# A change to a kernel

A Trainium2 kernel in raw Bass. Each change is traced through the code before it is run; then its result is given, and at the end why.

## The inputs

From the reference program:

~~~python
D_MODEL = 1024
BATCH = 1
SEQ = 256
DEPTH = 2
GRID_W = 64
CTX_LEN = 256
NORM_EPS = 1e-6
ROPE_THETA = 10000.0
Q_BLOCK = 128
GDN_HEADS = 8
GDN_DK = 64
GDN_DV = 64
GDN_CONV = 5
GDN_CHUNK = 64
GDN_QK_W = GDN_HEADS * GDN_DK
GDN_V_W = GDN_HEADS * GDN_DV
MLA_HEADS = 8
MLA_NOPE = 64
MLA_ROPE = 32
MLA_V = 64
MLA_Q_LORA = 256
MLA_KV_LORA = 128
NA_HEADS = 8
NA_DIM = 64
NA_WIN_H = 8
NA_WIN_W = 16
NA_W = NA_HEADS * NA_DIM
GQA_HEADS = 8
GQA_KV_HEADS = 2
GQA_DIM = 64
D_FF = -(-(8 * D_MODEL) // (3 * 256)) * 256
EVEN_SPLITS = (2 * GDN_QK_W + GDN_V_W, GDN_V_W, 2 * GDN_HEADS, 2 * GDN_HEADS, MLA_Q_LORA, MLA_KV_LORA, MLA_ROPE)
ODD_SPLITS = (NA_W, NA_W, NA_W, GQA_HEADS * GQA_DIM, GQA_KV_HEADS * GQA_DIM, GQA_KV_HEADS * GQA_DIM)
IN_EVEN = sum(EVEN_SPLITS)
IN_ODD = sum(ODD_SPLITS)
MIX_EVEN = GDN_V_W + MLA_HEADS * MLA_V
MIX_ODD = NA_W + GQA_HEADS * GQA_DIM
N_EVEN = (DEPTH + 1) // 2
N_ODD = DEPTH // 2
HEAD_DIM = 64
ATTN_WIDTH = D_MODEL // 2
KV_HEADS = 2
def setup_inputs(seed=0):
    out = dict(first_inputs(seed))
    for name, value in second_inputs(seed + 1).items():
        if name != "x":
            out[name + "_2"] = value
    return out
def setup_inputs(seed=0):
    import zlib
    import numpy as np
    out = dict(_drawn_inputs(seed))
    spreads = {}
    factors = {'mla_q_norm': 4.703,
     'mla_kv_norm': 2.98,
     'na_rpb': 12.351,
     'gqa_q_norm': 4.458,
     'gqa_k_norm': 4.477,
     'conv_ln_b_2': 4.665,
     'gdn_out_norm': 2.921}
    for name, (base, spread) in spreads.items():
        noise = np.random.default_rng([zlib.crc32(name.encode()), seed]).standard_normal(out[name].shape)
        drawn = base * np.exp(spread * noise) if base else spread * noise
        out[name] = jnp.asarray(drawn.astype(out[name].dtype))
    for name, factor in factors.items():
        out[name] = (out[name] * factor).astype(out[name].dtype)
    return out
~~~

## The kernel

This version passes the check below. Parts that the changes do not touch are left out, as marked.

~~~python
from contextlib import ExitStack
import concourse.bass as bass
from concourse import mybir
import numpy as np
F32 = mybir.dt.float32
I32 = mybir.dt.int32
ALU = mybir.AluOpType
ACT = mybir.ActivationFunctionType
AX = mybir.AxisListType.X
P = 128
D = 1024
KT = D // P
S = 256
T2 = 2 * S
GRID = 64
FF = 2816
# ... lines 17 to 20 left out
HEADS = 8
# ... lines 22 to 29 left out
EVEN_ODD = [0, 2, 4, 6, 1, 3, 5, 7]
# ... lines 31 to 36 left out
def pack_tiles(w, tiles, rows=None):
    rows = np.arange(w.shape[0]) if rows is None else rows
# ... lines 39 to 51 left out
def weight_blocks(x):
# ... lines 53 to 62 left out
    for i in range(2):
        if i == 1:
# ... lines 65 to 71 left out
            rows = np.concatenate([np.arange(512)] + [np.array(t) for t in paired(512)])
# ... lines 73 to 75 left out
    for i in range(2):
# ... lines 77 to 91 left out
        rows = np.concatenate([np.array(t) for t in paired(0)] + [np.arange(512, 1024)])
# ... lines 93 to 112 left out
def constant_parts():
# ... lines 114 to 123 left out
    for d in range(2):
        for lv in range(6):
            b = 1 << lv
            lo, hi = (i, j) if d == 0 else (j, i)
# ... lines 128 to 162 left out
VECTOR_SIZES = {
    "cond": 16, "b_mod": 96, "g_pre_mix": 16, "g_post_mix": 16, "g_pre_ffn": 16, "g_post_ffn": 16,
    "gdn_conv": 60, "gdn_out_norm": 1, "mla_q_norm": 2, "mla_kv_norm": 1, "gqa_q_norm": 1, "gqa_k_norm": 1,
    "norm_mix_pre": 16, "conv_dw": 2 * 2 * CONV, "conv_b": 4, "conv_ln_g": 4, "conv_ln_b": 4, "pool_scale": 4,
    "norm_mix_post": 16, "norm_mlp_pre": 16, "norm_mlp_post": 16,
}
def vector_parts(x):
# ... lines 170 to 183 left out
    for n in ("norm_mix_pre", "conv_b", "conv_ln_g", "conv_ln_b", "pool_scale", "norm_mix_post", "norm_mlp_pre", "norm_mlp_post"):
        v[n] = cols(x[n + "_2"])
    return v
class Counter:
    def __init__(self, sem):
        self.sem, self.n = sem, 0
    def reserve(self, k):
        b = self.n
        self.n += k
        return b
def need(eng, deps):
    for sig, count in deps:
        if count > 0:
            eng.wait_ge(sig.sem, count)
class Plan:
    ENGINES = ("sync", "gpsimd", "scalar", "vector", "tensor")
    def __init__(self, nc, ctx, const_at, vector_at, n_blocks):
# ... lines 201 to 205 left out
        self.const = self.sbuf("constants", sum(n for _, n in const_at.values()))
        self.vec = self.sbuf("vector_params", sum(n for _, n in vector_at.values()))
        self.ring = self.sbuf("weight_ring", RING * CB * P).rearrange("p (r n) -> p r n", r=RING)
        self.psum = ctx.enter_context(nc.psum_tensor("banks", [P, 8, 512], F32))
        self.chunk_arrived = [self.counter(f"chunk_arrived_{i}") for i in range(RING)]
# ... lines 211 to 213 left out
        self.steps = {"vector": self.counter("vector_order"), "scalar": self.counter("scalar_order")}
    def sbuf(self, name, n, dt=F32):
        return self.ctx.enter_context(self.nc.sbuf_tensor(name, [P, n], dt))[:, :]
    def counter(self, name):
        if name not in self.counters:
            self.counters[name] = Counter(self.ctx.enter_context(self.nc.semaphore(name)))
        return self.counters[name]
    def c(self, name):
        at, n = self.const_at[name]
        return self.const[:, at:at + n]
# ... lines 224 to 226 left out
    def bank(self, n, width=512):
        return self.psum[:, n, 0:width]
# ... lines 229 to 240 left out
            self.seen_chunk = c
    def add(self, **programs):
        self.programs.append(programs)
    def in_turn(self, eng, name):
        sig = self.steps[name]
        def step(ins):
            sig.n += 1
            ins.then_inc(sig.sem, 1)
# ... lines 249 to 255 stand in the diff
    after = []
    for m in range(n_m):
        e = out[who(m)]
# ... lines 259 to 264 stand in the diff
            if m >= nb:
                need(pe, [after[m - nb]])
            lo, hi = rows(m) if rows else (0, P)
            for k in range(n_k):
                if m == 0 and k_ready:
                    need(pe, k_ready(k))
                K.arrived(pe, first[m] + k)
                mm = pe.matmul(K.psum[lo:hi, banks[m % nb], 0:T], K.block(first[m] + k)[:, lo:hi], rhs(k), start=(k == 0), stop=(k == n_k - 1))
            mm.then_inc(made.sem, 1)
    def taker(mine):
        def program(eng):
            for m in range(n_m):
# ... lines 277 to 285 stand in the diff
    return list(last.values())
def token_stage(K, n_k, width, lhs, n_t, evac, deps, banks=(0, 1, 2, 3)):
    made, out = K.counter("products"), K.counter("taken_out_by_scalar")
    b, e = made.reserve(1), out.reserve(n_t)
    n = -(-width // P)
    first = K.next_blocks(n_k * n, (made, b + 1))
    def tensor(pe):
        need(pe, deps)
        for k in range(n_k):
            K.arrived(pe, first + k * n)
            for t in range(n_t):
                mm = pe.matmul(K.bank(banks[t], width), lhs(k, t), K.block(first + k * n, n)[:, 0:width], start=(k == 0), stop=(k == n_k - 1))
        mm.then_inc(made.sem, 1)
    def scalar(act):
        act.wait_ge(made.sem, b + 1)
        for t in range(n_t):
# ... lines 302 to 317 stand in the diff
                    act.wait_ge(summed.sem, su + i - K.n_square + 1)
                act.activation(K.square[:, i % K.n_square, 0:T], src, ACT.Square).then_inc(squared.sem, 1)
                i += 1
            act.wait_ge(summed.sem, su + i)
            if g >= 2:
# ... lines 323 to 328 stand in the diff
                pe.wait_ge(rooted.sem, ro + g - 1)
            for t in range(len(tiles)):
                pe.wait_ge(squared.sem, sq + i + 1)
                pe.matmul(K.bank(4 + g % 2, T), lhs, K.square[:, i % K.n_square, 0:T], start=(t == 0), stop=(t == len(tiles) - 1)).then_inc(summed.sem, 1)
                i += 1
    def vector(dve):
        step = K.in_turn(dve, "vector")
        for g in range(len(groups)):
            dve.wait_ge(rooted.sem, ro + g + 1)
            r = K.inverse[:, g % 2, 0:T]
            step(dve.reciprocal(r, K.root[:, g % 2, 0:T]))
# ... lines 340 to 346 stand in the diff
    def apply(dve, g, r, emit):
        for k in range(KT):
            for hf in halves:
# ... lines 350 to 356 stand in the diff
        for k in range(KT):
            act.wait_ge(applied.sem, ap + k + 1)
            for hf in halves:
                o = hf * S - lo
                ins = act.activation(out[:, k, o:o + S], out[:, k, o:o + S], ACT.Identity, bias=shift(k, hf))
            ins.then_inc(shifted.sem, 1)
    K.add(scalar=scalar)
    return (lambda k: [(shifted, b + k + 1)]), [(shifted, b + KT)]
# ... lines 365 to 380 stand in the diff
        self.banks = product_bank, turned_bank
        self.sig = [K.counter(x) for x in ("mod_product", "mod_kept", "mod_turned", "mod_added")]
        self.at = [x.reserve(1) for x in self.sig]
        self.first = K.next_blocks(4 * KT, (self.sig[0], self.at[0] + 1))
        self.row = K.root[:, self.at[0] % 2, :]
    def after(self, i):
        return [(self.sig[i], self.at[i] + 1)]
    def product(self, pe):
        need(pe, self.K.silu_ready)
        for k in range(KT):
            self.K.arrived(pe, self.first + 4 * k)
            mm = pe.matmul(self.K.bank(self.banks[0]), self.silu[:, k, :], self.K.block(self.first + 4 * k, 4), start=(k == 0), stop=(k == KT - 1))
        mm.then_inc(self.sig[0].sem, 1)
    def keep(self, act):
        if self.at[2] >= 2:
            act.wait_ge(self.sig[2].sem, self.at[2] - 1)
        need(act, self.after(0))
        act.activation(self.row, self.K.bank(self.banks[0]), ACT.Copy).then_inc(self.sig[1].sem, 1)
    def turn(self, pe):
        need(pe, self.after(1))
        for j in range(4):
            mm = pe.transpose(self.K.bank(self.banks[1])[:, j * P:j * P + P], self.row[:, j * P:j * P + P], self.K.c("ident"))
        mm.then_inc(self.sig[2].sem, 1)
    def add(self, dve):
        need(dve, self.after(2))
        bias = self.K.v("b_mod").rearrange("p (l m) -> p l m", l=2)[:, self.layer, 4 * self.n:4 * self.n + 4]
        two = self.K.bank(self.banks[1]).rearrange("p (j c x) -> p j c x", j=4, c=2)[:, :, :, 0]
        dve.tensor_tensor(out=self.mod[:, self.layer, 4 * self.n:4 * self.n + 4, :], in0=two, in1=bc(bias, 2, 2), op=ALU.add).then_inc(self.sig[3].sem, 1)
def modulation_stage(K, chunks):
    def tensor(pe):
        for i, c in enumerate(chunks):
            if i >= 2:
                need(pe, chunks[i - 2].after(1))
            c.product(pe)
            if i:
                if i >= 3:
                    need(pe, chunks[i - 3].after(3))
                chunks[i - 1].turn(pe)
        need(pe, chunks[-3].after(3))
# ... lines 420 to 426 left out
    K.add(tensor=tensor, scalar=scalar, vector=vector)
    return chunks[-1].after(3)
def gain_stage(K, deps, todo):
    sig = K.counter("gains")
    b = sig.reserve(1)
    def vector(dve):
        need(dve, deps)
        todo(dve, K.in_turn(dve, "vector")).then_inc(sig.sem, 1)
    K.add(vector=vector)
    return [(sig, b + 1)]
def attention_stage(K, units, length, n_q, scale, q, k, values, bias, out, deps, buf, place="ident"):
    nk = length // P
    scored, maxed, probed, turned, turned_out, weighed, normed = (K.counter(n) for n in ("scores", "maxima", "probabilities", "turned", "turned_out", "weighed", "normalised"))
    n = units * n_q
    sc, mx, pr, tu, to = (s.reserve(n) for s in (scored, maxed, probed, turned, turned_out))
    we, no = weighed.reserve(units), normed.reserve(units)
    prob, probT, small, rec = buf
    def tensor(pe):
        need(pe, deps)
        def score(i):
# ... lines 447 to 449 left out
            ps = K.bank(i % 2, length)
            b = bias(u, t) if bias else None
            mm = pe.matmul(ps, q(u, t), k(u), start=True, stop=b is None)
            if b is not None:
                w = b.shape[-1]
                mm = pe.matmul(ps[:, length - w:length], K.c(place), b, start=False, stop=True)
# ... lines 456 to 477 left out
    def scalar(act):
        for i in range(n + 1):
            if i < n:
# ... lines 481 to 483 left out
                act.activation(prob[:, i % 2, 0:length], K.bank(i % 2, length), ACT.Exp, bias=small[:, 2 + i % 2:3 + i % 2], scale=scale).then_inc(probed.sem, 1)
            if i >= 1:
# ... lines 486 to 490 left out
                act.activation(probT[:, u % 2, 0:nk, t * P:t * P + P], K.bank(2 + j % 2, length).rearrange("p (k n) -> p k n", k=nk), ACT.Copy).then_inc(turned_out.sem, 1)
    def vector(dve):
        step = K.in_turn(dve, "vector")
        def normalise(u):
            dve.wait_ge(weighed.sem, we + u + 1)
            p = 64 * (u % 2)
            ps = K.bank(4 + u % 2, n_q * P)
            step(dve.reciprocal(rec[p:p + 64, 0:n_q * P], ps[64 - p:128 - p, :]))
            dve.tensor_tensor(out=out(u), in0=ps[p:p + 64, :], in1=rec[p:p + 64, 0:n_q * P], op=ALU.mult).then_inc(normed.sem, 1)
        for i in range(n + 4):
            if i < n:
# ... lines 502 to 505 left out
                dve.tensor_scalar(small[:, 2 + i % 2:3 + i % 2], small[:, i % 2:i % 2 + 1], -scale, None, ALU.mult).then_inc(maxed.sem, 1)
            if i >= 4 and (i - 4) % n_q == n_q - 1:
                normalise((i - 4) // n_q)
    K.add(tensor=tensor, scalar=scalar, vector=vector)
    return [(normed, no + units)]
def rope_stage(K, items, rot, T, deps, tmp):
    turned, done = K.counter("rotated"), K.counter("roped")
    n = len(items)
    b, e = turned.reserve(n), done.reserve(n)
    def tensor(pe):
        need(pe, deps)
        for i, (x, lo, hi, *_) in enumerate(items):
            if i >= 2:
                pe.wait_ge(done.sem, e + i - 1)
            pe.matmul(K.psum[lo:hi, 4 + i % 2, 0:T], rot[lo:hi, lo:hi], x, start=True, stop=True).then_inc(turned.sem, 1)
    def vector(dve):
        step = K.in_turn(dve, "vector")
        need(dve, deps)
        for i, (x, lo, hi, cos, sin, out) in enumerate(items):
            dve.wait_ge(turned.sem, b + i + 1)
            dve.tensor_tensor(out=tmp[lo:hi, 0, 0:T], in0=K.psum[lo:hi, 4 + i % 2, 0:T], in1=sin, op=ALU.mult)
            step(dve.tensor_tensor(out=tmp[lo:hi, 1, 0:T], in0=x, in1=cos, op=ALU.mult))
            ins = dve.tensor_tensor(out=out, in0=tmp[lo:hi, 0, 0:T], in1=tmp[lo:hi, 1, 0:T], op=ALU.add)
            ins.then_inc(done.sem, 1)
            if i < n - 1:
# ... lines 531 to 537 stand in the diff
    for f in range(n_f):
        first += [K.next_blocks(KT, (made, b + 2 * f + 1)), K.next_blocks(KT, (made, b + 2 * f + 2))]
    def tensor(pe):
        need(pe, deps)
        for i in range(2 * n_f):
            if i >= 4:
                pe.wait_ge(mixed.sem, h + i // 2 - 1)
            for k in range(KT):
                if i == 0:
                    need(pe, k_ready(k))
                K.arrived(pe, first[i] + k)
                mm = pe.matmul(K.bank(i % 4, T), K.block(first[i] + k), u[:, k, 0:T], start=(k == 0), stop=(k == KT - 1))
            mm.then_inc(made.sem, 1)
    def scalar(act):
        for f in range(n_f):
            act.wait_ge(made.sem, b + 2 * f + 1)
            if f >= 2:
                act.wait_ge(mixed.sem, h + f - 1)
            act.activation(tmp[:, f % 2, 0:T], K.bank(2 * f % 4, T), ACT.Silu).then_inc(gated.sem, 1)
    def vector(dve):
        for f in range(n_f):
            dve.wait_ge(gated.sem, g + f + 1)
# ... lines 560 to 568 stand in the diff
    def get(self, *shape):
        n = int(np.prod(shape))
        for r in self.regions:
            if r[1] + n <= r[0].shape[-1]:
                ap = r[0][:, r[1]:r[1] + n]
                r[1] += n
                if len(shape) == 1:
                    return ap
                names = "abcd"[:len(shape)]
                return ap.rearrange(f"p ({' '.join(names)}) -> p {' '.join(names)}", **{x: y for x, y in zip(names, shape)})
        raise ValueError(f"no room for {shape}: {[(r[0].shape, r[1]) for r in self.regions]}")
def bc(ap, axis, n):
    ap = ap.unsqueeze(axis)
    return ap.to_broadcast([n if i == axis else s for i, s in enumerate(ap.shape)])
def gate_stage(K, u, rows2, kpe, G, deps, k_ready):
    made, out, at_act, at_dve, done = (K.counter(n) for n in ("gate_products", "gate_out", "gate_scalar", "gate_vector", "gates_ready"))
    b, o = made.reserve(3), out.reserve(1)
    sa, sv, rd = at_act.reserve(5), at_dve.reserve(3), done.reserve(1)
    first = K.next_blocks(KT, (made, b + 2))
    x, mag, ex, lg, g, beta, ea, gc, egc, ekd, gl_raw, gl, diff = (G[n] for n in ("x", "mag", "ex", "lg", "g", "beta", "ea", "gc", "egc", "ekd", "gl_raw", "gl", "diff"))
    sums = K.bank(3, 256)
    def tensor(pe):
# ... lines 591 to 596 left out
        for k in range(KT):
            mm = pe.matmul(K.psum[64:96, 0, :], K.block(first + k)[:, 64:96], u[:, k, :], start=(k == 0), stop=(k == KT - 1))
        mm.then_inc(made.sem, 1)
        pe.wait_ge(at_dve.sem, sv + 2)
        for d in range(2):
            pe.matmul(sums[:, 32 * d:32 * d + 32].rearrange("p (t h) -> p t h", t=4), K.c("upto")[:, P * d:P * d + P], g[:, :, 8 * d:8 * d + 8], start=True, stop=True)
        pe.matmul(sums[:, 64:128], K.c("halves"), g.rearrange("p t h -> p (t h)"), start=True, stop=True)
        for j in range(2):
            mm = pe.matmul(sums[:, 128 + 64 * j:192 + 64 * j], K.c("chunk")[:, P * j:P * j + P], g.rearrange("p t h -> p (t h)"), start=True, stop=True)
        mm.then_inc(made.sem, 1)
    ab = K.psum[:, 4:8, 0:32]
    def vector(dve):
        step = K.in_turn(dve, "vector")
# ... lines 610 to 612 left out
        step(dve.scalar_tensor_tensor(out=g, in0=x, scalar=0.0, in1=lg, op0=ALU.max, op1=ALU.add))
        dve.scalar_tensor_tensor(out=g, in0=g, scalar=-1.0, in1=bc(ea, 1, 4), op0=ALU.mult, op1=ALU.mult).then_inc(at_dve.sem, 1)
        dve.wait_ge(made.sem, b + 3)
        step(dve.tensor_copy(gc.rearrange("p d t h -> p (d t h)"), sums[:, 0:64]))
        dve.tensor_tensor(out=diff, in0=sums[:, 64:128].rearrange("p (t d h) -> p d t h", t=4, d=2), in1=gc, op=ALU.subtract).then_inc(at_dve.sem, 1)
# ... lines 618 to 621 left out
    def scalar(act):
        step = K.in_turn(act, "scalar")
        act.wait_ge(made.sem, b + 2)
        act.activation(kpe[64:96, :], K.psum[64:96, 0, :], ACT.Copy).then_inc(out.sem, 1)
        act.activation(ea, rows2[:, 0:16], ACT.Exp).then_inc(at_act.sem, 1)
        act.wait_ge(at_dve.sem, sv + 1)
        act.activation(beta, ab[:, :, 16:32], ACT.Sigmoid).then_inc(at_act.sem, 1)
        step(act.activation(mag, x, ACT.Abs))
        act.activation(ex, mag, ACT.Exp, scale=-1.0).then_inc(at_act.sem, 1)
# ... lines 631 to 634 left out
        act.activation(egc.rearrange("p d t h -> p (d t h)"), sums[:, 0:64], ACT.Exp)
        act.activation(ekd, diff, ACT.Exp)
        act.activation(gl_raw.rearrange("p j t h -> p (j t h)"), sums[:, 128:256], ACT.Exp).then_inc(at_act.sem, 1)
    K.add(tensor=tensor, vector=vector, scalar=scalar)
    return [(out, o + 1), (done, rd + 1), (at_act, sa + 5)]
def turn_stage(K, src, dst, deps):
    turned, out = K.counter("turned_tiles"), K.counter("turned_tiles_out")
    b, e = turned.reserve(4), out.reserve(4)
    def tensor(pe):
        need(pe, deps)
        for t in range(4):
            if t >= 2:
                pe.wait_ge(out.sem, e + t - 1)
            for m in range(4):
                mm = pe.transpose(K.bank(6 + t % 2)[:, m * P:m * P + P], src[:, m, t * P:t * P + P], K.c("ident"))
            mm.then_inc(turned.sem, 1)
    def scalar(act):
        for t in range(4):
            act.wait_ge(turned.sem, b + t + 1)
            act.activation(dst[:, t, :], K.bank(6 + t % 2), ACT.Copy).then_inc(out.sem, 1)
    K.add(tensor=tensor, scalar=scalar)
    return [(out, e + 4)]
def delta_unit(K, B, G, d, t, fill, adds, deps):
    names = ("d_rowsum", "d_erow", "d_diff", "d_decay", "d_kb", "d_kbT", "d_kbT_out", "d_raw", "d_mats", "d_mask", "d_prod", "d_prod_out", "d_pair", "d_grown", "d_uw", "d_uw_out", "d_vp", "d_new", "d_su", "d_state", "d_o", "d_o_out", "d_ug")
    sg = {n: K.counter(n) for n in names}
# ... lines 660 to 674 left out
    def hit(eng, name, k=1):
        eng.wait_ge(sg[name].sem, at[name] + k)
# ... lines 677 to 759 left out
    def scalar(act):
# ... lines 761 to 767 left out
        act.activation(kbT.rearrange("p i n -> p (i n)"), K.bank(2), ACT.Copy).then_inc(sg["d_kbT_out"].sem, 1)
        if fill[2]:
            fill[2].keep(act)
        for lv in range(1, 6):
            for gr in range(2):
                hit(act, "d_prod", 2 * lv + gr + 1)
                act.activation(A[:, 4 * gr:4 * gr + 4, :], four(gr), ACT.Copy).then_inc(sg["d_prod_out"].sem, 1)
        hit(act, "d_uw")
        act.activation(U, K.bank(0), ACT.Copy)
        act.activation(W.rearrange("p i n -> p (i n)"), K.bank(1), ACT.Copy).then_inc(sg["d_uw_out"].sem, 1)
        if fill[3]:
            fill[3].keep(act)
    def vector(dve):
        step = K.in_turn(dve, "vector")
# ... lines 782 to 792 left out
        rows = two(0)
# ... lines 794 to 804 left out
        step(dve.tensor_tensor(out=E, in0=E, in1=bc(upto, 1, 8), op=ALU.mult))
        hit(dve, "d_raw")
        dve.tensor_tensor(out=QK, in0=two(6), in1=E, op=ALU.mult)
        step(dve.tensor_tensor(out=C, in0=two(4), in1=E, op=ALU.mult))
# ... lines 809 to 835 left out
        for n, j in enumerate(order):
# ... lines 837 to 839 left out
            dve.tensor_tensor(out=nat(new[c]), in0=nat(U[c]), in1=K.psum[c, 2:4, 0:256].rearrange("p q (i n) -> p q i n", i=4), op=ALU.subtract).then_inc(sg["d_new"].sem, 1)
# ... lines 841 to 850 left out
    K.add(tensor=tensor, scalar=scalar, vector=vector)
    return [(sg["d_o_out"], at["d_o_out"] + 1), (sg["d_uw_out"], at["d_uw_out"] + 1)]
def even_mixer(K, R, u, deps, k_ready, mod_pieces):
    T = T2
# ... lines 855 to 860 left out
    G = R.gate
# ... lines 862 to 883 left out
    def scalar(act):
        act.wait_ge(clear.sem, cb + 1)
        for m in range(17):
            if m < 12:
# ... lines 888 to 890 left out
                act.activation(pads[m % 2][:, :, 2:2 + S], K.bank(m % 4).rearrange("p (s n) -> p s n", s=2), ACT.Copy).then_inc(padded.sem, 1)
# ... lines 892 to 898 left out
        step = K.in_turn(dve, "vector")
# ... lines 900 to 910 left out
    K.add(tensor=tensor, scalar=scalar, vector=vector, gpsimd=gpsimd)
# ... lines 912 to 921 left out
    _, _, unit_ready = scale_stage(K, [[qkvT[:, g, :]] for g in range(8)], T, K.c("halves"), 1.0, unit, ready_qkv + lora)
    ga = Area(R.u, R.y, R.arena[:, 10240:], R.m[:, 2048:])
    B = {"mats": [ga.get(8, P) for _ in range(5)], "ktok": ga.get(4, 512), "vtok": ga.get(4, 512)}
# ... lines 925 to 942 left out
    K.add(gpsimd=clear_states)
    ready = r1 + r2 + [(zero, z + 1)] + ready_g
    seen = set()
    carried = None
    for d, t in ((0, 0), (1, 1), (0, 1), (1, 0), (0, 2), (1, 3), (0, 3), (1, 2)):
        own = [mod_pieces.pop(0)(*banks) if mod_pieces else None for banks in ((3, 3), (2, 6), (7, 7))]
        ready = delta_unit(K, B, G, d, t, [carried] + own, t in seen, ready)
# ... lines 950 to 952 left out
    O = B["O"]
    def gated(dve, g, r, emit):
        step = K.in_turn(dve, "vector")
        step(dve.scalar_tensor_tensor(out=O[:, g, :], in0=O[:, g, :], scalar=K.v("gdn_out_norm"), in1=r, op0=ALU.mult, op1=ALU.mult))
        emit(dve.tensor_tensor(out=O[:, g, :], in0=O[:, g, :], in1=gate[:, g, :], op=ALU.mult))
    _, _, gdn_ready = scale_stage(K, [[O[:, g, :]] for g in range(4)], T, K.c("halves"), 1.0 / 64, gated, ready)
    def normed(x, gain):
        def apply(dve, g, r, emit):
# ... lines 961 to 964 left out
    _, _, rq = scale_stage(K, [[qd[:, 0, :], qd[:, 1, :]]], T, K.c("ones"), 1.0 / 256, normed([qd[:, 0, :], qd[:, 1, :]], K.v("mla_q_norm")), gdn_ready)
    _, _, rk = scale_stage(K, [[kvd[:, 0, :]]], T, K.c("ones"), 1.0 / 128, normed([kvd[:, 0, :]], K.v("mla_kv_norm")), rq)
# ... lines 967 to 971 left out
    tmp = ma.get(2, T)
    filled, fb = K.counter("ones_filled"), None
    fb = filled.reserve(1)
    K.add(gpsimd=lambda pool: (need(pool, rk), pool.memset(values, 1.0).then_inc(filled.sem, 1)))
# ... lines 976 to 986 left out
    lat = slice(S, T2)
# ... lines 988 to 990 left out
    spread, sb = K.counter("rotary_key_spread"), None
    sb = spread.reserve(1)
    K.add(vector=lambda dve: (need(dve, rr), dve.tensor_copy(k[64:96], bc(kpe[64:96, :], 1, 8)).then_inc(spread.sem, 1)))
    ready = rr + [(spread, sb + 1)] + mv + mk
    for c0, length in ((S, T2), (0, S)):
        ready = attention_stage(K, HEADS, length, 2, 96 ** -0.5,
# ... lines 997 to 1002 left out
def odd_mixer(K, R, u, deps, k_ready, table_ready):
# ... lines 1004 to 1007 left out
    tmp = area.get(2, T2)
    lat = slice(S, T2)
# ... lines 1010 to 1015 left out
    K.add(gpsimd=fill)
# ... lines 1017 to 1031 left out
    def head_norm(x, gain):
        def apply(dve, g, rs, emit):
            emit(dve.scalar_tensor_tensor(out=x(g), in0=x(g), scalar=K.v(gain), in1=rs, op0=ALU.mult, op1=ALU.mult))
        return apply
    _, _, r = scale_stage(K, [[gq[:, g, :]] for g in range(4)], S, K.c("halves"), 1.0 / 64, head_norm(lambda g: gq[:, g, :], "gqa_q_norm"), r)
    _, _, r = scale_stage(K, [[gk[:, 0, :]]], T2, K.c("halves"), 1.0 / 64, head_norm(lambda g: gk[:, 0, :], "gqa_k_norm"), r)
# ... lines 1038 to 1048 left out
def bias_load(K, R, rpb, deps):
    loaded = K.counter("bias_loaded")
    lb = loaded.reserve(16 * 4 * HEADS)
    def gpsimd(pool):
        need(pool, deps)
        for r in range(4):
            for h in range(HEADS):
                src = bass.AP(rpb.tensor, rpb.offset + (h * 15 + 7 - r) * 31 + 15 - 63, [[1, 64], [31, 4], [1, 64]])
                pool.dma_start(R.table[64 * (r % 2):64 * (r % 2) + 64, h, r // 2, :].rearrange("p (a b) -> p a b", a=4), src).then_inc(loaded.sem, 16)
    K.add(gpsimd=gpsimd)
    return [(loaded, lb + 16 * 4 * HEADS)]
def bias_window(K, R, deps):
    done = K.counter("bias_ready")
    db = done.reserve(1)
    def vector(dve):
        need(dve, deps)
        step = K.in_turn(dve, "vector")
        flat = R.table.rearrange("p h t (r c) -> p (h t r) c", c=64)
        step(dve.scalar_tensor_tensor(out=flat, in0=flat, scalar=8.0, in1=bc(K.c("window"), 1, 64), op0=ALU.mult, op1=ALU.mult))
        dve.tensor_tensor(out=flat, in0=flat, in1=bc(K.c("outside"), 1, 64), op=ALU.add).then_inc(done.sem, 1)
    K.add(vector=vector)
    return [(done, db + 1)]
def position_tables(K, R, deps):
    a, b = K.counter("angles"), K.counter("sines")
    ab, sb = a.reserve(1), b.reserve(1)
# ... lines 1074 to 1080 left out
        step = K.in_turn(dve, "vector")
# ... lines 1082 to 1088 left out
    def scalar(act):
# ... lines 1090 to 1092 left out
        act.activation(R.dsa_cos, quarter, ACT.Sin, bias=K.c("half_pi"), scale=-1.0).then_inc(b.sem, 1)
    K.add(vector=vector, scalar=scalar)
    return [(b, sb + 1)]
def sparse_mixer(K, R, layer, u, deps, k_ready):
# ... lines 1097 to 1103 left out
    tmp = area.get(2, S)
# ... lines 1105 to 1108 left out
    sums = [area.get(2, 16 + S) for _ in range(4)]
# ... lines 1110 to 1119 left out
    K.add(gpsimd=clear)
# ... lines 1121 to 1138 left out
    def convolve(dve):
        need(dve, r_conv)
        step = K.in_turn(dve, "vector")
        step(dve.tensor_tensor(out=cpad[:, :, CONV - 1:], in0=ga, in1=gs, op=ALU.mult))
# ... lines 1143 to 1152 left out
        for n, s in enumerate(sums):
            w = 1 << n
            lo = 2 * w - 1
# ... lines 1156 to 1158 left out
        for n, s in enumerate(sums):
            rows, m = slice(64 * (n % 2), 64 * (n % 2) + 64), n // 2
# ... lines 1161 to 1163 left out
    K.add(vector=convolve)
    mean, centred = K.counter("channel_means"), K.counter("centred")
    mb, xb = mean.reserve(1), centred.reserve(1)
    def mean_product(pe):
        pe.wait_ge(conv.sem, cd + 1)
        for m in range(2):
            mm = pe.matmul(K.bank(6, S), K.c("ones"), acc[:, m, :], start=(m == 0), stop=(m == 1))
# ... lines 1171 to 1176 left out
    K.add(tensor=mean_product, vector=centre)
    tokens = lambda k, t: u[:, k, t * P:t * P + P]
    def value(e, t, ps):
        e.activation(values[:, t, 0, 0:64], ps[:, 0:64], ACT.Copy)
        return e.activation(values[:, t, 1, 64:128], ps[:, 64:128], ACT.Copy)
    r = token_stage(K, KT, P, tokens, 2, value, r)
    r = token_stage(K, KT, 16, tokens, 2, lambda e, t, ps: e.activation(wi[:, t, :], ps, ACT.Copy, scale=1.0 / 32), r)
    def scaled(dve, g, rs, emit):
        for m in range(2):
            ins = dve.tensor_tensor(out=xc[:, m, :], in0=xc[:, m, :], in1=rs, op=ALU.mult)
        emit(ins)
    _, _, rc = scale_stage(K, [[xc[:, 0, :], xc[:, 1, :]]], S, K.c("ones"), 1.0 / 256, scaled, [(centred, xb + 1)], eps="ln_eps")
    act_done = K.counter("conv_activated")
    ad = act_done.reserve(1)
    def activate(act, after=rc):
        need(act, after)
        for m in range(2):
            ins = act.activation(xc[:, m, :], xc[:, m, :], ACT.Silu, bias=col("conv_ln_b", m), scale=col("conv_ln_g", m))
        ins.then_inc(act_done.sem, 1)
    K.add(scalar=activate)
    mix = R.mix2
    items = [(x, 0, P, R.dsa_cos, R.dsa_sin, x) for x in [q[:, i, :] for i in range(4)] + [kk[:, 0, :]] + [qi[:, i, :] for i in range(8)] + [ki[:, 0, :]]]
    rr = rope_stage(K, items, K.c("rot_dsa"), S, r + rc + R.positions_ready, tmp)
    dots, relued, added, masked = (K.counter(n) for n in ("index_dots", "index_relu", "index_added", "index_masked"))
    db, rb, ab, kb = dots.reserve(32), relued.reserve(32), added.reserve(32), masked.reserve(1)
# ... lines 1202 to 1210 left out
    def relus(act):
        for i in range(32):
            act.wait_ge(dots.sem, db + i + 1)
            if i >= 2:
                act.wait_ge(added.sem, ab + i - 1)
            act.activation(relu[:, i % 2, :], K.bank(i % 2, S), ACT.Relu).then_inc(relued.sem, 1)
    def select(dve):
        need(dve, rr)
        step = K.in_turn(dve, "vector")
        for t in range(2):
            for h in range(16):
                i = 16 * t + h
                dve.wait_ge(relued.sem, rb + i + 1)
                if h:
                    dve.wait_ge(added.sem, ab + i)
# ... lines 1226 to 1228 left out
                ins.then_inc(added.sem, 1)
            dve.wait_ge(added.sem, ab + 16 * t + 16)
            step(dve.tensor_tensor(out=work, in0=work, in1=causal[:, t, :], op=ALU.add))
            for _ in range(TOPK // 8):
# ... lines 1233 to 1237 left out
    K.add(tensor=dot_products, scalar=relus, vector=select)
    rc = matmul_stage(K, 2, 2, lambda k: xc[:, k, :], S, lambda e, m, ps: e.activation(mix[:, 4 + m, :], ps, ACT.Copy), [(act_done, ad + 1), (relued, rb + 32)] + rc)
    for g in range(2):
        rc = matmul_stage(K, 1, 1, lambda k, g=g: z[:, g, :], S, lambda e, m, ps, g=g: e.activation(mix[:, 6 + g, :], ps, ACT.Copy, scale=col("pool_scale", g)), rc + [(conv, cd + 2)])
    ra = attention_stage(K, HEADS, S, 2, 64 ** -0.5,
                         lambda h, t: q[64 * (h % 2):64 * (h % 2) + 64, h // 2, t * P:t * P + P],
                         lambda h: kk[64 * (h % 2):64 * (h % 2) + 64, 0, :], lambda h, kt: values[:, kt, h % 2, :],
                         lambda h, t: mask[:, t, :], lambda h: mix[64 * (h % 2):64 * (h % 2) + 64, h // 2, :], [(masked, kb + 1)] + rr + rc, buf)
    return ra + rc
class Regions:
    pass
def program(nc, weights, const, vectors, x, p_in, rows, rpb, positions, out, const_at, vector_at, n_blocks):
    with ExitStack() as ctx:
        K = Plan(nc, ctx, const_at, vector_at, n_blocks)
        R = Regions()
        h = K.sbuf("residual", KT * T2).rearrange("p (k n) -> p k n", k=KT)
        R.u, R.y, R.m = K.sbuf("normed", KT * T2), K.sbuf("branch", KT * T2), K.sbuf("mix", KT * T2)
        u, y, R.mix = (a.rearrange("p (k n) -> p k n", k=KT) for a in (R.u, R.y, R.m))
        R.arena = K.sbuf("arena", 10820 + 4096)
# ... lines 1257 to 1262 stand in the diff
        gains = K.sbuf("gains", 2 * 4 * 16).rearrange("p (l s k c) -> p l s k c", l=2, s=4, k=KT)
        silu = K.sbuf("silu_cond", KT * P).rearrange("p (k n) -> p k n", k=KT)
        R.rows = K.sbuf("decay_rows", 32)
        R.positions = K.sbuf("position_row", S, I32)
        gate = K.sbuf("gates", 64 * 11 + 16 + 128 + 64)
        ga = Area(gate)
        R.gate = {n: ga.get(4, 16) for n in ("x", "mag", "ex", "lg", "g", "beta")}
        R.gate["ea"] = ga.get(16)
        R.gate |= {n: ga.get(2, 4, 8) for n in ("gc", "egc", "ekd", "diff")}
        R.gate |= {"gl_raw": ga.get(2, 4, 16), "gl": ga.get(2, 8, 4)}
        loaded = K.counter("inputs_loaded")
        silued = K.counter("condition")
        lb = loaded.reserve(16 * 6)
        def load(act):
            for dst, src in ((K.const, const), (K.vec, vectors), (h.rearrange("p k n -> p (k n)"), x), (R.rows, rows.to_broadcast([P, 32])), (R.positions, positions.to_broadcast([P, S]))):
                act.dma_start(dst, src).then_inc(loaded.sem, 16)
        have = [(loaded, 16 * 5)]
        sb = silued.reserve(1)
# ... lines 1281 to 1286 left out
        K.add(scalar=load)
        K.add(scalar=condition)
        K.silu_ready = [(silued, sb + 1)]
        def gain_products(layer, slots):
            def todo(dve, step):
                for s in slots:
                    name, part = (("g_pre_mix", 1), ("g_post_mix", 2), ("g_pre_ffn", 4), ("g_post_ffn", 5))[s]
                    m = mod[:, layer, 8 * part:8 * part + 8, :]
                    g = bc(K.v(name)[:, 8 * layer:8 * layer + 8], 2, 2)
                    if s % 2 == 0:
                        step(dve.tensor_scalar(gains[:, layer, s], m, 1.0, None, ALU.add))
                        ins = dve.tensor_tensor(out=gains[:, layer, s], in0=gains[:, layer, s], in1=g, op=ALU.mult)
                    else:
                        ins = dve.tensor_tensor(out=gains[:, layer, s], in0=m, in1=g, op=ALU.mult)
                return ins
            return todo
        def gain(layer, s):
            return lambda k, hf: gains[:, layer, s, k, hf:hf + 1]
        def shift(layer, part):
            return lambda k, hf: mod[:, layer, 8 * part + k, hf:hf + 1]
        r = modulation_stage(K, [Modulation(K, 0, n, silu, mod, 4 + n % 2, 6 + n % 2) for n in range(4)])
        r = gain_stage(K, r + have, gain_products(0, (0,)))
        kr, r = modulated_norm(K, h, T2, 0, gain(0, 0), shift(0, 0), u, r)
        pieces = [lambda a, b, i=i, n=n: Modulation(K, i, n, silu, mod, a, b) for i, n in [(0, n) for n in range(4, 12)] + [(1, n) for n in range(12)]]
        r = even_mixer(K, R, u, r[:0], kr, pieces)
# ... lines 1312 to 1331 stand in the diff
                R.table = R.m.rearrange("p (h t n) -> p h t n", h=HEADS, t=2)
                table_loaded = bias_load(K, R, rpb, r)
# ... lines 1334 to 1343 stand in the diff
        pb = p_ready.reserve(16)
        r0 = r
        def load_p(act):
            need(act, r0)
            act.dma_start(pT, p_in).then_inc(p_ready.sem, 16)
        K.add(scalar=load_p)
        u2 = R.u[:, 0:KT * S].rearrange("p (k n) -> p k n", k=KT)
        y2 = R.y[:, 0:KT * S].rearrange("p (k n) -> p k n", k=KT)
        R.mix2 = R.m[:, 0:KT * S].rearrange("p (k n) -> p k n", k=KT)
# ... lines 1353 to 1363 stand in the diff
            base = made.n
            r = matmul_stage(K, FF2 // P, KT, lambda k: u2[:, k, :], S, lambda e, m, ps: e.activation(hidden[:, m, :], ps, ACT.Relu), [], k_ready=kr)
            qb = sqd.reserve(FF2 // P)
            def squares(dve, base=base, hidden=hidden):
                for m in range(FF2 // P):
                    dve.wait_ge(made.sem, base + m + 1)
# ... lines 1370 to 1381 stand in the diff
        def store(sp):
            need(sp, final)
            sp.dma_start(out, lat).then_inc(stored.sem, 16)
            sp.wait_ge(stored.sem, 16)
        assert K.taken == n_blocks, (K.taken, n_blocks)
        block = ctx.enter_context(nc.Block())
        @block.sync
        def _(sp):
# ... lines 1390 to 1395 left out
        def _(pool):
# ... lines 1397 to 1400 left out
        def _(act):
# ... lines 1402 to 1405 left out
        def _(dve):
# ... lines 1407 to 1410 left out
        def _(pe):
# ... lines 1412 to 1414 left out
def kernel(**inputs):
# ... lines 1416 to 1430 left out
    xT = np.ascontiguousarray(tokens.T.reshape(KT, P, T2).transpose(1, 0, 2)).reshape(P, KT * T2)
    pT = np.ascontiguousarray(x["p_2"][:, 0].reshape(2, S, 2, P).transpose(3, 0, 2, 1))
    rows = np.concatenate([x["gdn_a_log"][0][:, EVEN_ODD].reshape(1, 16), x["gdn_dt_bias"][0][:, EVEN_ODD].reshape(1, 16)], 1)
    arrays = {"weights": weights, "const": const, "vectors": vectors, "tokens": xT, "ple": pT, "rows": np.ascontiguousarray(rows),
# ... lines 1435 to 1441 left out
    return np.ascontiguousarray(o.transpose(2, 1, 0)).reshape(1, S, D)
~~~

## The check

Each version is built for the chip and then run in the instruction-level simulator with its race detector on. The run must end, and the outputs must be finite and agree with the reference within bounds. A version can fail by a data race, a semaphore race, a deadlock, NaN or inf, wrong values, a read of memory that it has not written, or a refusal by the build. The simulator fills memory that was never written with NaN and refuses most reads of bytes that still belong to an earlier tile.

## Change 1, to the kernel above

~~~diff
--- before.py
+++ after.py
@@ -249,7 +249,7 @@
             eng.wait_ge(sig.sem, sig.n)
             return ins
         return step
-def matmul_stage(K, n_m, n_k, rhs, T, evac, deps, who=None, k_ready=None, rows=None, name="product", banks=(0, 1, 2, 3)):
+def matmul_stage(K, n_m, n_k, rhs, T, evac, deps, who=None, k_ready=None, rows=None, banks=(0, 1, 2, 3), squares=False):
     who = who or (lambda m: "scalar")
     made, out = K.counter("products"), {e: K.counter(f"taken_out_by_{e}") for e in ("scalar", "vector")}
     b = made.reserve(n_m)
@@ -259,6 +259,19 @@
         after.append((e, e.reserve(1) + 1))
     first = [K.next_blocks(n_k, (made, b + m + 1)) for m in range(n_m)]
     nb = len(banks)
+    added = K.counter("squares_added")
+    sb = added.reserve(n_m - 1) if squares else 0
+    scalar_out = out["scalar"]
+    def sum_squares(dve):
+        for m in range(1, n_m):
+            dve.wait_ge(scalar_out.sem, after[m][1])
+            if m > 1:
+                dve.wait_ge(added.sem, sb + m - 1)
+            dve.tensor_tensor(out=K.sums[:, 0:T], in0=K.sums[:, 0:T], in1=K.square[:, m % 2, 0:T], op=ALU.add).then_inc(added.sem, 1)
+    def square(act, m, ps):
+        if m >= 3:
+            act.wait_ge(added.sem, sb + m - 2)
+        return act.activation(K.square[:, m % 2, 0:T] if m else K.sums[:, 0:T], ps, ACT.Square)
     def tensor(pe):
         need(pe, deps)
         for m in range(n_m):
@@ -277,9 +290,14 @@
                 if who(m) == mine:
                     lo, hi = rows(m) if rows else (0, P)
                     eng.wait_ge(made.sem, b + m + 1)
-                    evac(eng, m, K.psum[lo:hi, banks[m % nb], 0:T]).then_inc(out[mine].sem, 1)
+                    ins = evac(eng, m, K.psum[lo:hi, banks[m % nb], 0:T])
+                    if squares:
+                        ins = square(eng, m, K.psum[lo:hi, banks[m % nb], 0:T])
+                    ins.then_inc(out[mine].sem, 1)
         return program
-    K.add(tensor=tensor, scalar=taker("scalar"), vector=taker("vector"))
+    K.add(tensor=tensor, scalar=taker("scalar"), vector=sum_squares if squares else taker("vector"))
+    if squares:
+        return [after[-1], (added, sb + n_m - 1)]
     last = {}
     for sig, count in after:
         last[sig.sem.name if hasattr(sig.sem, "name") else id(sig)] = (sig, count)
@@ -302,16 +320,16 @@
             evac(act, t, K.bank(banks[t], width)).then_inc(out.sem, 1)
     K.add(tensor=tensor, scalar=scalar)
     return [(out, e + n_t)]
-def scale_stage(K, groups, T, lhs, scale, apply, deps, eps="eps", n_apply=None, src_ready=None):
+def scale_stage(K, groups, T, lhs, scale, apply, deps, eps="eps", n_apply=None, src_ready=None, sums=None):
     squared, summed, rooted, applied = (K.counter(n) for n in ("squared", "summed", "rooted", "applied"))
-    n = sum(len(g) for g in groups)
-    sq, su, ro = squared.reserve(n), summed.reserve(n), rooted.reserve(len(groups))
+    n = 1 if sums is not None else sum(len(g) for g in groups)
+    sq, su, ro = squared.reserve(n if sums is None else 0), summed.reserve(n), rooted.reserve(len(groups))
     ap = applied.reserve(n_apply or len(groups))
     def scalar(act):
         need(act, deps)
-        i = 0
+        i = 0 if sums is None else 1
         for g, tiles in enumerate(groups):
-            for t, src in enumerate(tiles):
+            for t, src in enumerate(tiles if sums is None else []):
                 if src_ready:
                     need(act, src_ready(t))
                 if i >= K.n_square:
@@ -323,6 +341,10 @@
                 act.wait_ge(applied.sem, ap + (g - 1) * (n_apply or len(groups)) // len(groups))
             act.activation(K.root[:, g % 2, 0:T], K.bank(4 + g % 2, T), ACT.Sqrt, bias=K.c(eps), scale=scale).then_inc(rooted.sem, 1)
     def tensor(pe):
+        if sums is not None:
+            need(pe, deps)
+            pe.matmul(K.bank(4, T), lhs, sums, start=True, stop=True).then_inc(summed.sem, 1)
+            return
         i = 0
         for g, tiles in enumerate(groups):
             if g >= 2:
@@ -340,7 +362,7 @@
             apply(dve, g, r, lambda ins: ins.then_inc(applied.sem, 1))
     K.add(scalar=scalar, tensor=tensor, vector=vector)
     return applied, ap, [(applied, ap + (n_apply or len(groups)))]
-def modulated_norm(K, h, T, lo, gain, shift, out, deps):
+def modulated_norm(K, h, T, lo, gain, shift, out, deps, src_ready=None):
     shifted = K.counter("shifted")
     b = shifted.reserve(KT)
     halves = range(lo // S, 2) if T == T2 or lo else range(2)
@@ -350,7 +372,7 @@
                 o = hf * S - lo
                 ins = dve.scalar_tensor_tensor(out=out[:, k, o:o + S], in0=h[:, k, hf * S:hf * S + S], scalar=gain(k, hf), in1=r[:, o:o + S], op0=ALU.mult, op1=ALU.mult)
             emit(ins)
-    applied, ap, ready = scale_stage(K, [[h[:, k, lo:lo + T] for k in range(KT)]], T, K.c("ones"), 1.0 / D, apply, deps, n_apply=KT)
+    applied, ap, ready = scale_stage(K, [[h[:, k, lo:lo + T] for k in range(KT)]], T, K.c("ones"), 1.0 / D, apply, deps, n_apply=KT, src_ready=src_ready)
     if shift is None:
         return (lambda k: [(applied, ap + k + 1)]), ready
     def scalar(act):
@@ -365,16 +387,19 @@
 def residual(K, h, T, lo, y, gain, deps):
     halves = range(lo // S, 2)
     def apply(dve, g, r, emit):
-        step = K.in_turn(dve, "vector")
-        for k in range(KT):
-            for hf in halves:
-                o = hf * S - lo
-                ins = dve.scalar_tensor_tensor(out=y[:, k, o:o + S], in0=y[:, k, o:o + S], scalar=gain(k, hf), in1=r[:, o:o + S], op0=ALU.mult, op1=ALU.mult)
-        step(ins)
-        for k in range(KT):
-            emit(dve.tensor_tensor(out=h[:, k, lo:lo + T], in0=h[:, k, lo:lo + T], in1=y[:, k, 0:T], op=ALU.add))
-    _, _, ready = scale_stage(K, [[y[:, k, 0:T] for k in range(KT)]], T, K.c("ones"), 1.0 / D, apply, deps, n_apply=KT)
-    return ready
+        marks = K.steps["vector"]
+        for k in range(KT + 1):
+            if k < KT:
+                for hf in halves:
+                    o = hf * S - lo
+                    ins = dve.scalar_tensor_tensor(out=y[:, k, o:o + S], in0=y[:, k, o:o + S], scalar=gain(k, hf), in1=r[:, o:o + S], op0=ALU.mult, op1=ALU.mult)
+                ins.then_inc(marks.sem, 1)
+                marks.n += 1
+            if k:
+                dve.wait_ge(marks.sem, marks.n - (k < KT))
+                emit(dve.tensor_tensor(out=h[:, k - 1, lo:lo + T], in0=h[:, k - 1, lo:lo + T], in1=y[:, k - 1, 0:T], op=ALU.add))
+    applied, ap, ready = scale_stage(K, [[y[:, k, 0:T] for k in range(KT)]], T, K.c("ones"), 1.0 / D, apply, deps, n_apply=KT, sums=K.sums[:, 0:T])
+    return ready, lambda k: [(applied, ap + k + 1)]
 class Modulation:
     def __init__(self, K, layer, n, silu, mod, product_bank, turned_bank):
         self.K, self.layer, self.n, self.silu, self.mod = K, layer, n, silu, mod
@@ -531,7 +556,7 @@
                 dve.wait_ge(done.sem, e + i + 1)
     K.add(tensor=tensor, vector=vector)
     return [(done, e + n)]
-def feed_forward(K, u, T, n_f, hidden, tmp, y, deps, k_ready):
+def feed_forward(K, u, T, n_f, hidden, tmp, y, deps, k_ready, meanwhile=None):
     made, gated, mixed = K.counter("pairs"), K.counter("gated"), K.counter("hidden")
     b, g, h = made.reserve(2 * n_f), gated.reserve(n_f), mixed.reserve(n_f)
     first = []
@@ -560,9 +585,11 @@
             dve.wait_ge(made.sem, b + 2 * f + 2)
             dve.tensor_tensor(out=hidden[:, f, 0:T], in0=K.bank((2 * f + 1) % 4, T), in1=tmp[:, f % 2, 0:T], op=ALU.mult).then_inc(mixed.sem, 1)
     K.add(tensor=tensor, scalar=scalar, vector=vector)
+    if meanwhile:
+        meanwhile()
     return matmul_stage(K, KT, n_f, lambda k: hidden[:, k, 0:T], T,
                         lambda e, m, ps: e.activation(y[:, m, 0:T], ps, ACT.Copy), [],
-                        k_ready=lambda k: [(mixed, h + k + 1)], banks=(4, 5, 6, 7))
+                        k_ready=lambda k: [(mixed, h + k + 1)], banks=(4, 5, 6, 7), squares=True)
 class Area:
     def __init__(self, *regions):
         self.regions = [[r, 0] for r in regions]
@@ -1257,6 +1284,7 @@
         K.n_square = 2
         K.square = K.sbuf("squares", 2 * T2).rearrange("p (i n) -> p i n", i=2)
         K.root = K.sbuf("roots", 2 * T2).rearrange("p (i n) -> p i n", i=2)
+        K.sums = K.root[:, 1]
         K.inverse = K.sbuf("inverses", 2 * T2).rearrange("p (i n) -> p i n", i=2)
         K.small = K.sbuf("attention_small", 4)
         mod = K.sbuf("modulation", 2 * 48 * 2).rearrange("p (l m c) -> p l m c", l=2, m=48)
@@ -1312,20 +1340,21 @@
         rest = gain_stage(K, r, gain_products(0, (1, 2, 3)))
         rest = gain_stage(K, rest, gain_products(1, (0, 1, 2, 3)))
         r = r + rest
-        r = matmul_stage(K, KT, KT, lambda k: R.mix[:, k, :], T2, lambda e, m, ps: e.activation(y[:, m, :], ps, ACT.Copy), r)
-        r = residual(K, h, T2, 0, y, gain(0, 1), r)
+        r = matmul_stage(K, KT, KT, lambda k: R.mix[:, k, :], T2, lambda e, m, ps: e.activation(y[:, m, :], ps, ACT.Copy), r, squares=True)
+        r, tiles = residual(K, h, T2, 0, y, gain(0, 1), r)
+        table_ready = []
         for layer in range(2):
             T, lo = (T2, 0) if layer == 0 else (S, S)
             if layer == 1:
-                kr, _ = modulated_norm(K, h, T2, 0, gain(1, 0), shift(1, 0), u, r)
+                kr, _ = modulated_norm(K, h, T2, 0, gain(1, 0), shift(1, 0), u, [], tiles)
                 full = R.arena
                 R.arena = full[:, 0:10820]
                 R.mixed = full[:, 10820:10820 + KT * S].rearrange("p (k n) -> p k n", k=KT)
                 r = odd_mixer(K, R, u, r, kr, table_ready)
                 R.arena = full
-                r = matmul_stage(K, KT, KT, lambda k: R.mixed[:, k, :], S, lambda e, m, ps: e.activation(y[:, m, 0:S], ps, ACT.Copy), r)
-                r = residual(K, h, S, S, y, gain(1, 1), r)
-            kr, _ = modulated_norm(K, h, T, lo, gain(layer, 2), shift(layer, 3), u, r)
+                r = matmul_stage(K, KT, KT, lambda k: R.mixed[:, k, :], S, lambda e, m, ps: e.activation(y[:, m, 0:S], ps, ACT.Copy), r, squares=True)
+                r, tiles = residual(K, h, S, S, y, gain(1, 1), r)
+            kr, _ = modulated_norm(K, h, T, lo, gain(layer, 2), shift(layer, 3), u, [], tiles)
             fa = Area(R.arena)
             hidden, tmp = fa.get(22, T), fa.get(2, T)
             if layer == 0:
@@ -1334,10 +1363,8 @@
             else:
                 R.angle, R.turns, R.quarter, R.dsa_sin, R.dsa_cos = (R.m[:, 2048 + S * i:2048 + S * i + S] for i in range(5))
                 R.positions_ready = position_tables(K, R, r)
-            r = feed_forward(K, u, T, FF // P, hidden, tmp, y, [], kr)
-            if layer == 0:
-                table_ready = bias_window(K, R, table_loaded)
-            r = residual(K, h, T, lo, y, gain(layer, 3), r)
+            r = feed_forward(K, u, T, FF // P, hidden, tmp, y, [], kr, (lambda: table_ready.extend(bias_window(K, R, table_loaded))) if layer == 0 else None)
+            r, tiles = residual(K, h, T, lo, y, gain(layer, 3), r)
         lat = h[:, :, S:T2]
         pT = R.u[:, KT * S:KT * S + 4 * S].rearrange("p (l k n) -> p l k n", l=2, k=2)
         p_ready = K.counter("ple_loaded")
@@ -1353,11 +1380,11 @@
         for layer in range(2):
             def plain(name, layer=layer):
                 return lambda k, hf: K.v(name)[:, 8 * layer + k:8 * layer + k + 1]
-            kr, _ = modulated_norm(K, h, S, S, plain("norm_mix_pre"), None, u2, r)
+            kr, _ = modulated_norm(K, h, S, S, plain("norm_mix_pre"), None, u2, [], tiles)
             r = sparse_mixer(K, R, layer, u2, r, kr)
-            r = matmul_stage(K, KT, KT, lambda k: R.mix2[:, k, :], S, lambda e, m, ps: e.activation(y2[:, m, :], ps, ACT.Copy), r)
-            r = residual(K, h, S, S, y2, plain("norm_mix_post"), r)
-            kr, _ = modulated_norm(K, h, S, S, plain("norm_mlp_pre"), None, u2, r)
+            r = matmul_stage(K, KT, KT, lambda k: R.mix2[:, k, :], S, lambda e, m, ps: e.activation(y2[:, m, :], ps, ACT.Copy), r, squares=True)
+            r, tiles = residual(K, h, S, S, y2, plain("norm_mix_post"), r)
+            kr, _ = modulated_norm(K, h, S, S, plain("norm_mlp_pre"), None, u2, [], tiles)
             hidden = R.arena[:, 0:FF2 // P * S].rearrange("p (k n) -> p k n", n=S)
             sqd = K.counter("hidden_squared")
             made = K.counter("taken_out_by_scalar")
@@ -1370,12 +1397,14 @@
                     dve.tensor_tensor(out=hidden[:, m, :], in0=hidden[:, m, :], in1=hidden[:, m, :], op=ALU.mult).then_inc(sqd.sem, 1)
             K.add(vector=squares)
             r = matmul_stage(K, KT, FF2 // P, lambda k, hidden=hidden: hidden[:, k, :], S, lambda e, m, ps: e.activation(y2[:, m, :], ps, ACT.Copy), r,
-                             k_ready=lambda k, qb=qb: [(sqd, qb + k + 1)])
-            r = residual(K, h, S, S, y2, plain("norm_mlp_post"), r)
-            r = matmul_stage(K, KT, KT, lambda k: lat[:, k, :], S, lambda e, m, ps: e.activation(y2[:, m, :], ps, ACT.Sigmoid), r)
+                             k_ready=lambda k, qb=qb: [(sqd, qb + k + 1)], squares=True)
+            r, tiles = residual(K, h, S, S, y2, plain("norm_mlp_post"), r)
+            r = matmul_stage(K, KT, KT, lambda k: lat[:, k, :], S, lambda e, m, ps: e.activation(y2[:, m, :], ps, ACT.Sigmoid), [], k_ready=tiles)
             def embed(dve, m, ps):
                 K.in_turn(dve, "vector")(dve.tensor_tensor(out=y2[:, m, :], in0=y2[:, m, :], in1=ps, op=ALU.mult))
                 return dve.tensor_tensor(out=lat[:, m, :], in0=lat[:, m, :], in1=y2[:, m, :], op=ALU.add)
+            embedded = K.counter("taken_out_by_vector")
+            tiles = lambda k, base=embedded.n: [(embedded, base + k + 1)]
             r = matmul_stage(K, KT, 2, lambda k, layer=layer: pT[:, layer, k, :], S, embed, r + [(p_ready, pb + 16)], who=lambda m: "vector")
         stored = K.counter("stored")
         final = r
~~~

### Trace

1. The diff by hunk.
 - `matmul_stage`: drops `name`, adds `squares`; counter `squares_added`; the vector's `sum_squares` and scalar's `square` touch `K.sums` and `K.square[:, m % 2]`; the return becomes two pairs.
 - `scale_stage`: `sums` replaces the squaring by one matmul into bank 4.
 - `modulated_norm`: gains `src_ready`.
 - `residual`: pipelines scaling and adding with `vector_order`; returns per-tile signals.
 - `feed_forward`: `meanwhile` hook, and `squares=True` on banks 4 to 7.
 - `program`: `K.sums = K.root[:, 1]`; `bias_window` moves; norms take `[]` and `tiles`; the sigmoid product takes `k_ready=tiles`; embed yields new `tiles`.

2. Does the rotation of `K.square` hold? With n_m = 8, square 0 goes to `K.sums`, square 1 to slot 1, square 2 to slot 0. Square 3 reuses slot 1 and waits `added >= sb + 1`, which is the add of m=1. Square 4 waits sb+2, the add of m=2 (slot 0). Square 7 waits sb+5, the add of m=5 (slot 1). The add of m waits `after[m][1]`, the scalar's increment for that m, which sits on the Square. Add 1 also needs square 0, whose increment is included in that count. Each later add waits `sb + m - 1`, the previous add's increment, so the read of `K.sums` follows its write. The number of adds is 7, equal to `reserve(n_m - 1)`.

3. The `evac` activation lost its own increment. The Square behind it on the ScalarE queue carries one. The Trainium skill's PSUM page calls the ScalarE queue strict FIFO, and an increment on an engine instruction fires at its completion. The PE reuses a bank only after `need(pe, [after[m - nb]])`, by which time both PSUM reads are done. Activation PSUM to SBUF in fp32 is legal, and the vector add has two SBUF inputs starting at partition 0.

4. Who still uses `root[:, 1]` when square 0 writes it? The users are `Modulation.row` for odd indices, odd groups in `scale_stage`, and the earlier sums.
 - After the even mixer, `gain_stage` for both layers reads all of `mod`, so the transposes reading the rows have completed; the product's PE waits `r + rest`, and the scalar waits `made`.
 - Odd groups: the reciprocal precedes `applied`, which flows through `r` into the mix product's deps. Groups 1 and 3 of the four gqa groups are of this kind.
 - Earlier sums: the scalar waited `summed` at `su + 1` in the previous residual, and PE needed `added` before that matmul.
 No overlap remains on the printed lines.

5. Slots 0 and 1 of `K.square` at squares 2 and 1: the previous readers are a norm's eight matmuls, and the scalar passed `act.wait_ge(summed.sem, su + i)` with i = 8 before its Sqrt. In the other direction, a norm's first squares overwrite slots read by `sum_squares`; the scalar waits `tiles(0)`, and `applied` comes after `rooted`, after the sums matmul, after all seven adds.

6. `scale_stage` with `sums`: i starts at 1, the inner loop is empty, the scalar waits `su + 1`, and `summed.reserve(1)` matches the one increment. `squared.reserve(0)` leaves that counter level. PE runs `need(pe, deps)` with the last product taken out and the last add, then writes bank 4. In the feed-forward banks 4 to 7 held products; the wait on `after[-1]` includes all eight counts. The Sqrt writes `root[:, 0]`, not the sums. Its earlier reader, the preceding reciprocal, is behind a completed stage. The total of squares over y is the same quantity as the previous accumulated matmul, since every such `evac` is a plain Copy.

7. `residual` by hand, with marks at n0 after the reciprocal. k=0: scale tile 0, n0+1, no add. k=1: scale tile 1, n0+2, then wait n0+1, add tile 0. k=7: scale 7, n0+8, wait n0+7, add 6. k=8: no scaling; `k < KT` is false, so wait n0+8, add 7. For two halves the increment is on the second, and the VectorE queue is FIFO. Eight emits match `n_apply=KT`, and `ap + k + 1` names the add of tile k exactly.

8. Do the norms with deps `[]` lose an order? The scalar waits `applied` (in the norm after embed, `taken_out_by_vector`) for t = 0 to 7 one by one before reading h[:, t]. By the Sqrt all eight are met, the old `r`. PE has no dep of its own, but each matmul waits `squared`, and the first follows the residual's Sqrt that read bank 4. The vector apply follows `rooted`, so its reads of h and writes of u follow everything. Layer 1's first norm takes the T2, lo=0 tiles, so both halves are present.

9. The sigmoid product has deps `[]`. At m=0 PE waits tile k before reading `lat[:, k, :]`, through k=7. The scalar's first write to `y2[:, 0]` waits for `made` of m=0, hence for all eight adds, so the residual's reads of y2 are finished. Banks 0 to 3 were released by the residual's deps on the same PE stream.

10. Embed signals: `embedded.n` is taken before `matmul_stage` reserves, so tile k is `base + k + 1`, the increment on the add into `lat[:, m]`. The value is bound by default argument. `r` from the sigmoid product keeps lat from being overwritten while PE reads it, and the wait on `p_ready` stays.

11. `bias_window` moves ahead of `sum_squares` on the vector queue. Could this lock? Square 3 waits for add 1, which waits for the table's DMAs; those need only the residual ready before the feed-forward. No cycle. `table_ready` is a list extended during layer 0, before layer 1 passes it to `odd_mixer`. It no longer orders after the final product, yet `R.m` has no printed user in that interval.

12. The MLP's second product: the vector runs the hidden squaring first, on `base + m + 1` of the scalar count, then `sum_squares`. The inner function named `squares` does not collide with the keyword. The removed `name` argument could be used by a call in omitted lines; no printed call passes it. One semaphore is added, and `K.sums` takes no new space.

13. Weighing: the riskiest access is square 0 into the shared `root[:, 1]`, closed by the wait on `made` behind `r + rest` and by `summed` at `su + 1`. Next is the early start of norms on `tiles`, closed by per-tile `applied` or, after embed, by per-tile `taken_out_by_vector`. No printed line leaves a fault open, so the version is expected to pass.

Verdict before the run: it passes the check (chance of passing: 88 in 100).

### Result

The version passed the check.

## Why change 1 passed

A near version deadlocked:

~~~text
DeadlockException: Deadlock detected!
simulate(): machine quiescent with 76 timeline(s) still parked — deadlock:
  core 0 I-1402: parked on SemWait { wait: SyncWait { sync_type: semaphore, id: 116, ant_name: Some("summed"), wait_mode: sem_ge_imm, wait_value: Some(32), wait_reg: None }, receive_overhead_ns: 8 }
  core 0 I-184: parked on SemWait { wait: SyncWait { sync_type: semaphore, id: 171, ant_name: Some("pairs"), wait_mode: sem_ge_imm, wait_value: Some(1), wait_reg: None }, receive_overhead_ns: 0 }
[cut]
~~~

From that version to this one:

~~~diff
--- before.py
+++ after.py
@@ -324,5 +324,5 @@
     squared, summed, rooted, applied = (K.counter(n) for n in ("squared", "summed", "rooted", "applied"))
     n = 1 if sums is not None else sum(len(g) for g in groups)
-    sq, su, ro = squared.reserve(n), summed.reserve(n), rooted.reserve(len(groups))
+    sq, su, ro = squared.reserve(n if sums is None else 0), summed.reserve(n), rooted.reserve(len(groups))
     ap = applied.reserve(n_apply or len(groups))
     def scalar(act):
~~~

The risk is bookkeeping: a stage given `sums` squares nothing, yet shares the cumulative `squared` counter with later stages. In `scale_stage` the squaring loop is `for t, src in enumerate(tiles if sums is None else [])`, and the passing version matches it with `squared.reserve(n if sums is None else 0)`. The deciding rule comes from the code: on a cumulative counter that later stages also use, `reserve` must advance it by exactly the increments the stage makes.

The near version reserved n = 1. Printed stages before the first residual reserve 8 + 8 + 4 + 2 + 1 = 23 squares, and as many sums. The residual adds one real `summed` increment, giving 24, but its `squared` reservation moves the base to 24 with only 23 increments made. In the following norm PE's matmul i waits for `squared` at 25 + i. Eight squares reach only 31, so the matmul with i = 7, needing 32, never starts. `summed` stops at 24 + 7 = 31, and ScalarE's `act.wait_ge(summed.sem, su + i)` asks for 24 + 8 = 32: the value in the message. The parked `pairs` wait for 1 is likely downstream, since the first feed-forward product needs that norm. The other parked waits are cut.

Reuse of `K.sums` is held separately by `made`, `summed` and `added`.

On a chip. No chip run of this version is shown, and a pass in the simulator leaves that open.

The trace in hindsight. The forecast was right. Step 6 decided it: the empty inner loop beside `squared.reserve(0)` is the pair that the near version broke.

Step 4 is false in "reads all of `mod`": `gain_products` reads parts 1, 2, 4 and 5, never the shift parts 0 and 3. Step 5 is false in "a norm's eight matmuls" and "i = 8" for the mix products: the last stage before the first one has one tile, so i = 1, and the convolution's has two. Step 11 is false in "no longer orders after the final product": `bias_window` waited only on `table_loaded`, and the vector's taker there was empty, so that order never existed.

Steps 4, 11 and 12 lean on printed lines only. The result settles step 11's lock question and step 12's `name` doubt.

To carry over. When a stage stops making increments on a cumulative counter that later stages also use, check that its reservation falls by the same amount, by counting reservations against increments through the next stage that waits on it.
